# A change to a kernel

A Trainium2 kernel in raw Bass. Each change is traced through the code before it is run; then its result is given, and at the end why.

## The inputs

From the reference program:

~~~python
D_MODEL = 1024
BATCH = 1
SEQ = 256
DEPTH = 2
N_META = 16
D_ATTN = D_MODEL // 2
D_RNN = D_MODEL - D_ATTN
N_HEADS = 8
QK_NOPE = 64
QK_ROPE = 32
QK_HEAD = QK_NOPE + QK_ROPE
V_HEAD = D_ATTN // N_HEADS
Q_LORA = 384
KV_LORA = 256
ROPE_BASE = 10000.0
N_RNN_BLOCKS = 8
RNN_BLOCK = D_RNN // N_RNN_BLOCKS
CONV_W = 4
LRU_C = 8.0
D_FF = 2816
N_EXPERTS = 8
TOP_K = 2
D_FF_EXPERT = 1408
Q_BLOCK = 128
EPS = 1e-6
N_DENSE = (DEPTH + 1) // 2
N_MOE = DEPTH // 2
SPLITS = (Q_LORA, Q_LORA + KV_LORA, Q_LORA + KV_LORA + QK_ROPE, Q_LORA + KV_LORA + QK_ROPE + D_RNN)
D_IN = Q_LORA + KV_LORA + QK_ROPE + 2 * D_RNN
kernel_name = "hymba_mla_rglru_moe_trunk"
~~~

The reference program's inputs, by name, type and shape:

~~~text
x: float32 [1, 256, 1024]
positions: int32 [1, 256]
meta_tokens: float32 [16, 1024]
norm_mix_g: float32 [2, 1024]
w_in: float32 [2, 1024, 1696]
q_norm_g: float32 [2, 384]
w_uq: float32 [2, 384, 768]
kv_norm_g: float32 [2, 256]
w_ukv: float32 [2, 256, 1024]
q_head_g: float32 [2, 96]
k_head_g: float32 [2, 96]
conv_w: float32 [2, 4, 512]
conv_b: float32 [2, 512]
w_a: float32 [2, 8, 64, 64]
b_a: float32 [2, 512]
w_i: float32 [2, 8, 64, 64]
b_i: float32 [2, 512]
lru_lambda: float32 [2, 512]
attn_out_g: float32 [2, 512]
rnn_out_g: float32 [2, 512]
w_out: float32 [2, 1024, 1024]
norm_ffn_g: float32 [2, 1024]
ffn_w_gate: float32 [1, 1024, 2816]
ffn_w_up: float32 [1, 1024, 2816]
ffn_w_down: float32 [1, 2816, 1024]
router_w: float32 [1, 1024, 8]
moe_w_gate: float32 [1, 8, 1024, 1408]
moe_w_up: float32 [1, 8, 1024, 1408]
moe_w_down: float32 [1, 8, 1408, 1024]
~~~

## The kernel

This version passes the check below. Parts that the changes do not touch are left out, as marked.

~~~python
import concourse.bass as bass
from concourse import mybir
from concourse.alu_op_type import AluOpType as ALU
from contextlib import ExitStack, contextmanager
import numpy as np
F32 = mybir.dt.float32
F32R = mybir.dt.float32r
I32 = mybir.dt.int32
U32 = mybir.dt.uint32
ACT = mybir.ActivationFunctionType
AX = mybir.AxisListType
P = 128
D = 1024
KD = D // P
SEQ, NMETA = 256, 16
T = SEQ + NMETA
DEPTH = 2
DH2 = D // 2
CH = DH2 // P
NH, NOPE, ROPE = 8, 64, 32
# ... lines 21 to 30 left out
EPS = 1e-6
TILES = [(0, NMETA), (NMETA, P), (NMETA + P, P)]
# ... lines 33 to 39 left out
C_ID, C_LT = 0, P
# ... lines 41 to 78 left out
def tiles(l):
    return (0, 1, 2) if l < DEPTH - 1 else (1, 2)
def first_token(l):
    return TILES[tiles(l)[0]][0]
class Block:
    def __init__(self, bank, order, before, per_order=0, per_before=0):
        self.bank, self.order, self.before = bank, order, before
        self.per_order, self.per_before = per_order, per_before
    def ready(self, i=0):
        return self.order + 1 + self.per_order * i
    def emptied(self, i=0):
        return self.before + self.per_before * i
class Plan:
    def __init__(self):
        self.order, self.before, self.blocks, self.turn = 0, [0] * 8, {}, 0
    def add(self, name, bank=None):
        if bank is None:
            bank, self.turn = self.turn % 4, self.turn + 1
        self.blocks[name] = Block(bank, self.order, self.before[bank])
        self.order += 1
        self.before[bank] += 1
    def loop(self, name, banks, times):
        per = [banks.count(b) for b in range(8)]
        for j, b in enumerate(banks):
            self.blocks[name, j] = Block(b, self.order + j, self.before[b] + banks[:j].count(b), len(banks), per[b])
        self.order += len(banks) * times
        for b in range(8):
            self.before[b] += per[b] * times
class Chain:
    def __init__(self, eng, sem):
        self.eng, self.sem, self.base, self.n = eng, sem, 0, 0
    def link(self, ins):
        ins.then_inc(self.sem, 1)
        self.n += 1
        self.eng.wait_ge(self.sem, self.base + self.n)
    @contextmanager
    def loop(self, times, per):
        start = self.base + self.n
        with self.eng.Fori(0, times) as i:
            self.base, self.n = start + per * i, 0
            yield i
            assert self.n == per, self.n
# ... lines 121 to 123 left out
XR0 = QL + KVL + ROPE
W_IN_COLS = [(0, QL), (QL, KVL + ROPE), (XR0, GC), (XR0 + GC, GC), (XR0 + DH2, GC), (XR0 + DH2 + GC, GC)]
CHUNK_OF_IN = [0, 1, 2, 3, 6, 7]
UQ, UKV, WO = 4, 5, 8
W_IN_PIECES = [(0, m * P, P) for m in range(QC)] + [(1, 0, P), (1, P, P), (1, KVL + ROPE - QKH, QKH)]
W_IN_PIECES += [(j, m * P, P) for j in range(2, 6) for m in range(2)]
# ... lines 130 to 138 stand in the diff
MIX0 = [0, PER_MIX + N_FF]
SPLIT0 = [0, MIX_SPLIT + 2 * N_FF]
FF0, FFS0 = PER_MIX, MIX_SPLIT
MOE0, MOES0 = MIX0[1] + PER_MIX, SPLIT0[1] + MIX_SPLIT
def plan_blocks():
# ... lines 144 to 149 left out
    for l in range(DEPTH):
        def add(*name, bank=None):
            pl.add((l, *name), bank)
        for k, (n, c) in enumerate(IN_BLOCKS[:N_IN - CH]):
# ... lines 154 to 176 left out
        add("gt", 0, bank=5)
        add("qrt", bank=4)
        for h in range(NH):
            add("kbc", h)
        for what, t in ATTENTION[l]:
            if what == "scores":
                for h in range(NH):
                    add("s", t, h)
            elif what == "gt":
                add("gt", t, bank=GT_BANK[t])
            elif what == "meta":
                add("p", t, META, bank=6)
            elif what == "values":
# ... lines 190 to 224 left out
META = NH
def items(t):
    return (META,) if t == 0 else tuple(range(NH + 1))
SUMS0, _k = {}, 0
for _l in range(DEPTH):
    for _t in tiles(_l):
        SUMS0[_l, _t] = _k
        _k += len(items(_t)) - 1
POWERS, _k = {}, 0
for _l in range(DEPTH):
    for _name in [("att", _t) for _t in tiles(_l)] + ["n2"] * _l:
        _k += 1
        POWERS[_l, _name] = _k
ROWS_DONE = {}
for _l in range(DEPTH):
    for _name in ["lat", "qk"]:
        ROWS_DONE[_l, _name] = len(ROWS_DONE) + 1
MIXHI = [0, CH * (len(tiles(0)) + 1)]
def build(nc, ins, out):
    pl = plan_blocks()
    B = pl.blocks
    x, positions, meta = ins["x"], ins["positions"], ins["meta_tokens"]
    with ExitStack() as ctx:
        def sem(name):
            return ctx.enter_context(nc.semaphore(name))
        def sb(name, shape, dt=F32, to=ctx):
            return to.enter_context(nc.sbuf_tensor(name, shape, dt))
        ps = ctx.enter_context(nc.psum_tensor("ps", [P, 8, 512], F32))
        raw = sb("raw", [P, RAW, SLOT])
        whi = sb("whi", [P, SPL, PIECE], F32R)
        wlo = sb("wlo", [P, SPL, PIECE], F32R)
        con = sb("con", [P, C_ALL])
        vrow = sb("vrow", [P, P])
        vec = sb("vec", [P, P])
        hT = sb("hT", [P, KD, T])
        u32 = sb("u32", [P, KD, T])
        other = ExitStack()
        score2 = sb("score2", [P, NH, T], to=other)
        other.close()
        uhi = sb("uhi", [P, KD, T], F32R)
        ulo = sb("ulo", [P, KD, T], F32R)
        one = sb("one", [P, 1])
        mhalf = sb("mhalf", [P, 1])
        cosT = sb("cosT", [P, T])
        sinT = sb("sinT", [P, T])
        rt = sb("rt", [P, 3, NH])
        rv = sb("rv", [P, 5])
# ... lines 272 to 276 left out
        small = sb("small", [P, 3, 5, NH])
# ... lines 278 to 285 left out
        gt = sb("gt", [P, CH, T], to=mixer)
# ... lines 287 to 289 left out
        kr = sb("kr", [P, 3, T], to=mixer)
        qT = sb("qT", [P, NH, T], to=mixer)
        kT = sb("kT", [P, NH, T], to=mixer)
        vt = sb("vt", [P, 3, DH2], to=mixer)
        other = ExitStack()
        ksq = sb("ksq", [P, NH, T], to=other)
        other.close()
# ... lines 297 to 302 left out
        osb = sb("osb", [P, 2, DH2], to=mixer)
        pm = kr[:, :, :].rearrange("p a t -> p (a t)")[:, DH2:DH2 + 2 * P].rearrange("p (a n) -> p a n", a=2)
        ckvm = osb[:, 1, P:P + KVC * P].rearrange("p (k n) -> p k n", k=KVC)
        mixer.close()
        other = ExitStack()
        rnh = sb("rnh", [P, CH, T + CONV - 1], F32R, to=other)
        rnl = sb("rnl", [P, CH, T], F32R, to=other)
        other.close()
# ... lines 311 to 351 left out
        filled = sem("filled")
        emptied = [sem(f"emptied{b}") for b in range(8)]
# ... lines 354 to 374 left out
        var_done = sem("var_done")
# ... lines 376 to 386 left out
        v0_done = sem("v0_done")
        spread_done = sem("spread_done")
        pm_done = sem("pm_done")
        b_done = sem("b_done")
        gt_done = sem("gt_done")
# ... lines 392 to 397 stand in the diff
        n2_filled = sem("n2_filled")
        n2_root = sem("n2_root")
        n1_root = sem("n1_root")
        rn_root = sem("rn_root")
# ... lines 402 to 444 left out
        ident = con[:, C_ID:C_ID + P]
        def col(name, l, k=0, rows=slice(0, P)):
            first, per = ROWS[name]
            n = first + l * per + k
            return vec[rows, n:n + 1]
        def fill(eng, b, i=0):
            if b.before or b.per_before:
# ... lines 452 to 454 left out
        def bank(b, rows=slice(0, P), cols=slice(0, T)):
            return ps[rows, b.bank, cols]
        FFB = B["ff0", 0].order
        def piece_used(s):
            for l in range(DEPTH):
                j = s - SPLIT0[l]
                if 0 <= j < N_IN:
                    return B[(l, *IN_BLOCKS[j])].ready()
                if N_IN <= j < MIX_SPLIT:
                    return B[l, "wo", j - N_IN].ready()
# ... lines 465 to 470 left out
        def mix_piece(l, j):
            if j < N_IN:
# ... lines 473 to 475 left out
            n, m = divmod(j - N_IN, 2)
# ... lines 477 to 485 left out
                w = HALF_A if n < 4 else HALF_B
                return MOE0 + n, piece_of(MOE0 + n, 4, w, 0, w)[:, 2 * m:2 * m + 2, :]
            return MOE0 + n, piece_of(MOE0 + n, 2 if n == 11 else 3, D, m * 512, 512)
        def placed(ring, s, src):
            k, n = src.shape[1], src.shape[2]
            return ring[:, s % SPL, 0:k * n].rearrange("p (k c) -> p k c", k=k)
        scores = [u32, u32[:, :, NMETA:], score2]
        def mix_in(kk, rows):
            if kk < CH:
                return mx[:, 0, kk, rows], mx[:, 1, kk, rows]
            return rnh[:, kk - CH, rows], rnl[:, kk - CH, rows]
        def matmul3(pe, dst, w, xs, start, stop, swap=False):
            (wh, wl), (xh, xl) = w, xs
            pe.matmul(dst, wh, xh, start=start, stop=False, skip_group_check=True)
# ... lines 500 to 508 left out
        def _(sp):
# ... lines 510 to 514 left out
            def mixer_loads(l):
                pieces = {0: 3, 1: 6, 2: 8, 3: 10, 6: 12, 7: 14, 8: 16, 9: 18, 10: 20, 11: 22}
                for j in range(PER_MIX):
# ... lines 518 to 521 left out
                    elif old in (UQ, UKV):
                        freed(n, need_filled=B[(l, "uq", NH - 1) if old == UQ else (l, "v", 2)].ready())
# ... lines 524 to 529 left out
                    elif j == UKV:
                        src, k, c = ins["w_ukv"][l].rearrange("(k p) c -> p k c", p=P), KVC, NH * (NOPE + VH)
# ... lines 532 to 534 left out
                    if not l and not j:
                        for m in range(QC):
                            v = slice(m * P, (m + 1) * P)
# ... lines 538 to 542 left out
                    if j == 3:
                        if l:
                            sp.wait_ge(filled, B[0, "wi", CH - 1].ready())
# ... lines 546 to 605 left out
        def _(pool):
# ... lines 607 to 640 left out
            def power(ap):
                n[0] += 1
                pool.wait_ge(var_done, n[0])
                pool.tensor_tensor(ap, ap, mhalf[0:ap.shape[0], :].to_broadcast(list(ap.shape)), ALU.pow)\
                    .then_inc(rstd_done, 1)
# ... lines 646 to 648 left out
            link(pool.tensor_tensor(z, z, mhalf[:, :].to_broadcast([P, DEPTH * CH]), ALU.pow))
# ... lines 650 to 663 left out
            for l in range(DEPTH):
                pool.wait_ge(lat_done, 5 * l + 5)
                many = ckv[:, :, 0:NMETA].rearrange("p k (o n) -> p k o n", o=1).to_broadcast([P, KVC, NH, NMETA])
# ... lines 667 to 669 left out
                pool.wait_ge(emptied[b.bank], b.before + 1)
                own = con[:, C_OWN:C_OWN + NH].rearrange("p (h o) -> p h o", o=1).to_broadcast([P, NH, VH])
# ... lines 672 to 674 left out
                def metas(t):
                    m = TILES[t][1]
                    turn = len(tiles(0)) * l + tiles(l).index(t)
                    pool.wait_ge(exp_done, NH * (turn + 1))
                    pool.tensor_copy(pm[0:m, t % 2, :].rearrange("p (h n) -> p h n", h=NH), scores[t][0:m, :, 0:NMETA])\
# ... lines 680 to 686 stand in the diff
                if l == 0:
                    average_power(0)
                metas(2)
                average_power(1)
                average_power(2)
                if l:
# ... lines 693 to 697 left out
                    power(rv[:, 3:5])
        @block.scalar
        def _(act):
# ... lines 701 to 708 left out
            act.dma_start(xin[0:NMETA, 0, :], meta).then_inc(x_in[0], 16)
# ... lines 710 to 718 left out
            act.dma_start(posi[NOPE:QKH, :], positions.to_broadcast([ROPE, SEQ])).then_inc(pos_in, 16)
# ... lines 720 to 731 left out
            def mix(l, *js):
                for j in js:
                    split(SPLIT0[l] + j, *mix_piece(l, j))
            def ff(c, i=0, chunks=0):
                split(FFS0 + c, *ff_piece(c), i, chunks)
            def take(b, dst, func=ACT.Copy, rows=slice(0, P), cols=slice(0, T), done=None, i=0, **kw):
                act.wait_ge(filled, b.ready(i))
                act.activation(dst, bank(b, rows, cols), func, **kw).then_inc(emptied[b.bank], 1)
            def chunk(phase, c, c0, split_it=True):
                act.wait_ge(h_done, KD * phase + c + 1)
                l, g = divmod(phase, 2)
                if split_it:
                    act.activation(uhi[:, c, c0:T], hT[:, c, c0:T], ACT.Copy,
                                   scale=col(("norm_mix_g", "norm_ffn_g")[g], l, c)).then_inc(uhi_done, 1)
                dst = u32 if split_it else qT
                act.activation(dst[:, c, c0:T], hT[:, c, c0:T], ACT.Square).then_inc(nsq_done, 1)
            def root_all(b, dst, n, done):
                act.wait_ge(filled, b.ready())
                act.activation(dst, bank(b), ACT.Sqrt, bias=eps[:, :], scale=1.0 / n).then_inc(emptied[b.bank], 1)
                act.wait_ge(emptied[b.bank], b.before + 1)
                mark().then_inc(done, 1)
            def root_rows(b, rows):
                act.wait_ge(filled, b.ready())
                act.activation(rr[0:rows, :], bank(b, slice(0, rows)), ACT.Sqrt, bias=eps[0:rows, :])\
                    .then_inc(emptied[b.bank], 1)
                act.wait_ge(emptied[b.bank], b.before + 1)
                mark().then_inc(rows_root, 1)
            def first_high(c):
                act.wait_ge(h_done, c + 1)
                act.activation(uhi[:, c, :], hT[:, c, :], ACT.Copy, scale=col("norm_mix_g", 0, c)).then_inc(uhi_done, 1)
            def first_squares(cs):
                for c in cs:
                    act.activation(u32[:, c, :], hT[:, c, :], ACT.Square).then_inc(nsq_done, 1)
            def tables():
                act.wait_ge(angle, 1)
                act.activation(sinT[NOPE:QKH, :], rope[NOPE:QKH, 2, :], ACT.Sin).then_inc(sine, 1)
                act.wait_ge(angle, 2)
                act.activation(cosT[NOPE:QKH, :], rope[NOPE:QKH, 3, :], ACT.Sin).then_inc(sine, 1)
                act.wait_ge(splus, 1)
                act.activation(spt[:, 1, :], spt[:, 0, :], ACT.Exp, scale=-1.0).then_inc(splus_e, 1)
# ... lines 772 to 780 left out
            for l in range(DEPTH):
# ... lines 782 to 788 left out
                for k, (name, c) in enumerate(IN_BLOCKS[:N_IN - CH]):
                    if (name, c) == ("xr", 1):
                        root_rows(B[l, "latss"], 2)
                    if name == "xr" and c == 0:
                        act.wait_ge(cq_raw, 6 * l + 6)
                        act.activation(u32[:, 0:QC, :], cq[:, :, :], ACT.Square).then_inc(squares, 1)
                        act.activation(u32[:, QC:QC + KVC, :], ckv[:, :, :], ACT.Square).then_inc(squares, 1)
                        act.activation(kr[NOPE:QKH, 2, :], kr[NOPE:QKH, 0, :], ACT.Square).then_inc(krsq_done, 1)
# ... lines 797 to 799 left out
                def queries(hs):
                    r = slice(0, QKH)
                    for h in hs:
                        b = B[l, "uq", h]
                        act.wait_ge(filled, b.ready())
                        act.activation(qT[r, h, :], bank(b, r), ACT.Copy, scale=col("q_head_g", l, 0, r))
                        act.activation(u32[r, h, :], bank(b, r), ACT.Square).then_inc(emptied[b.bank], 1)
                queries(range(NH // 2))
                act.wait_ge(hba_done, 1)
                for name, dst, bias in (("wa", ta, hba), ("wi", tb, hbi)):
                    for c in range(CH):
                        b = B[l, name, c]
                        n = l * CH + c
                        act.wait_ge(filled, b.ready())
# ... lines 814 to 827 left out
                for h in range(NH):
                    b = B[l, "kn", h]
                    r = slice(0, NOPE)
                    act.wait_ge(filled, b.ready())
                    act.activation(kT[r, h, :], bank(b, r), ACT.Copy)
                    act.activation(ksq[r, h, :], bank(b, r), ACT.Square).then_inc(emptied[b.bank], 1)
# ... lines 834 to 836 left out
                for t in range(3):
                    take(B[l, "v", t], vt[:, t, :], cols=slice(0, DH2))
                act.wait_ge(s_done, l + 1)
                act.activation(ta[:, :, :], ta[:, :, :], ACT.Sqrt, scale=0.25).then_inc(root_done, 1)
                root_rows(B[l, "qkss"], 2 * NH)
                b = B[l, "qrt"]
                act.wait_ge(filled, b.ready())
                for t in range(3):
                    n = TILES[t][1]
                    q = act.activation(rt[0:n, t, :], ps[0:n, b.bank, NH * t:NH * t + NH], ACT.Copy, scale=QKH ** -0.5)
# ... lines 847 to 849 left out
                def gate_square(c):
                    act.wait_ge(gt_done, CH * l + c + 1)
                    act.activation(ta[:, c, :], gt[:, c, :], ACT.Square).then_inc(gsq_done, 1)
                def gate_tanh(c):
                    act.wait_ge(ginner, CH * l + c + 1)
                    act.activation(ta[:, c, :], ta[:, c, :], ACT.Tanh, scale=0.7978845608028654).then_inc(gtanh, 1)
                def rnn_square(c):
                    act.wait_ge(rnn_done, CH * l + c + 1)
                    act.activation(ta[:, c, :], xc[:, c, :], ACT.Square).then_inc(squares, 1)
                def exponential(t, h):
                    lead, n = TILES[t]
                    keys = lead + n
                    act.activation(scores[t][0:n, h, 0:keys], scores[t][0:n, h, 0:keys], ACT.Exp,
                                   bias=small[0:n, t, 1, h:h + 1], accum_out=small[0:n, t, 2, h:h + 1]).then_inc(exp_done, 1)
                def turned(t, h):
                    b = B[l, "p", t, h]
                    act.wait_ge(filled, b.ready())
                    if h >= 2:
                        act.wait_ge(pv_done, SUMS0[l, t] + h - 1)
                    act.activation(pT[:, 1, 0:t * P], ps[:, b.bank, 0:t * P], ACT.Copy).then_inc(emptied[b.bank], 1)
                def out_high(t):
                    lead, n = TILES[t]
                    b = B[l, "ot", t]
                    act.wait_ge(filled, b.ready())
                    for c in range(CH):
                        act.activation(mx[:, 0, c, lead:lead + n], ps[:, b.bank, c * P:c * P + n], ACT.Copy,
                                       scale=col("attn_out_g", l, c)).then_inc(mixhi, 1)
                def rn_high():
                    for c in range(CH):
                        act.wait_ge(rg_done, CH * l + c + 1)
                        act.activation(rnh[:, c, c0:T], tb[:, c, c0:T], ACT.Copy).then_inc(mixhi, 1)
                def exponentials(t, after=None):
                    act.wait_ge(sc_done, len(tiles(0)) * l + tiles(l).index(t) + 1)
                    for h in range(NH):
# ... lines 884 to 894 stand in the diff
                if l == 0:
                    exponentials(0)
                exponentials(1)
                gate_square(1)
                gate_tanh(0)
                mix(l, N_IN + 1)
                gate_square(2)
# ... lines 902 to 922 stand in the diff
                    if m >= SPL and l == 0:
                        ff(m - SPL)
                    chunk(2 * l + 1, m, c0, split_it=l == 0)
                if l == 0:
                    act.wait_ge(n2_filled, 1)
                    act.activation(rsb[:, :], ps[:, 4, 0:T], ACT.Sqrt, bias=eps[:, :], scale=1.0 / D).then_inc(n2_root, 1)
                    def tanh_gate(k):
                        act.wait_ge(gs_done, k)
                        act.activation(tff[:, :, :], gsf[:, :, :], ACT.Tanh, scale=0.5).then_inc(sgff, 1)
# ... lines 932 to 958 left out
            act.wait_ge(filled, b.ready())
            act.activation(rr[0:NE, 0:SEQ], ps[0:NE, b.bank, 0:SEQ], ACT.Copy).then_inc(emptied[b.bank], 1)
            act.wait_ge(emptied[b.bank], b.before + 1)
            mark().then_inc(lgs_done, 1)
            w(0, 0, 0)
            for hf in range(2):
                for t in range(2):
                    act.wait_ge(filled, B["ut", t, hf].ready())
                    act.wait_ge(rstd_done, POWERS[1, "n2"])
                    act.activation(uhi[:, :, :].rearrange("p k t -> p (k t)")[:, t * D + hf * 512:t * D + hf * 512 + 512],
                                   ps[:, B["ut", t, hf].bank, :], ACT.Copy, scale=rv[:, t + 3:t + 4]).then_inc(tok_hi, 1)
            w(0, 0, 1, 2)
            def experts(p):
# ... lines 972 to 981 left out
                def expert(e, gathers, more, first=False):
                    n0 = [base[bk] + XB[bk] * e for bk in range(2)]
                    used = W0 + EP * (e + e0)
                    def sigmoid(hf, width):
                        act.wait_ge(w_used, used + 8 * hf + 4)
                        act.activation(sg[:, 0:2 * width].rearrange("p (b n) -> p b n", b=2), ps[:, 0:2, 0:width],
                                       ACT.Tanh, scale=0.5).then_inc(sg_done, 1)
                    def turned(k0, bks):
                        for bk, cnt, blk in bks:
                            act.wait_ge(xr_full[bk], n0[bk] + blk)
                            act.activation(heh[:, k0:k0 + cnt, :], ps[:, 6 + bk, 0:cnt * P].rearrange("p (k n) -> p k n", k=cnt),
                                           ACT.Copy).then_inc(xr_hi[bk], 1)
                            k0 += cnt
# ... lines 995 to 1041 left out
        def _(dve):
# ... lines 1043 to 1058 left out
            def mix(l, *js):
                for j in js:
                    lo(SPLIT0[l] + j, *mix_piece(l, j))
            def ff(c, i=0, chunks=0):
                lo(FFS0 + c, *ff_piece(c), i, chunks)
            def rows(l, name, n):
                dve.wait_ge(rows_root, ROWS_DONE[l, name])
                dve.reciprocal(rr[0:n, :], rr[0:n, :]).then_inc(rows_done, 1)
# ... lines 1067 to 1071 left out
            def turned_in(c):
                b = B["x", c]
                dve.wait_ge(filled, b.ready())
                dve.tensor_copy(hT[:, c, :], bank(b)).then_inc(emptied[b.bank], 1)
                dve.engine_nop().then_inc(h_done, 1)
# ... lines 1077 to 1079 left out
            dve.wait_ge(filled, b.ready())
            dve.tensor_copy(vec[:, :], ps[:, b.bank, 0:P]).then_inc(emptied[b.bank], 1)
            dve.wait_ge(emptied[b.bank], b.before + 1)
            dve.engine_nop().then_inc(vec_done, 1)
# ... lines 1084 to 1090 left out
            for l in range(DEPTH):
# ... lines 1092 to 1097 left out
                def scaled(name, c):
# ... lines 1099 to 1102 left out
                    dve.wait_ge(filled, b.ready())
                    dve.tensor_tensor(dst, bank(b, r), rsb[r, :], ALU.mult).then_inc(emptied[b.bank], 1)
                    dve.wait_ge(emptied[b.bank], b.before + 1)
                for k, (name, c) in enumerate(IN_BLOCKS[:N_IN - CH]):
# ... lines 1107 to 1109 left out
                    if name != "xr":
                        dve.engine_nop().then_inc(cq_raw, 1)
                    mix(l, k + SPL)
                    if (name, c) == ("xr", 1):
                        rows(l, "lat", 2)
                    if (name, c) == ("xr", 2):
                        for bc, lat, g, cs in (("cqbc", cq, "q_norm_g", QC), ("kvbc", ckv, "kv_norm_g", KVC)):
                            b = B[l, bc]
                            dve.wait_ge(filled, b.ready())
                            for m in range(cs):
                                dve.scalar_tensor_tensor(lat[:, m, :], lat[:, m, :], col(g, l, m), bank(b), ALU.mult,
                                                         ALU.mult).then_inc(lat_done, 1)
                            dve.engine_nop().then_inc(emptied[b.bank], 1)
                    if name == "xr":
                        cw = [vec[:, ROWS["conv_w"][0] + (l * CONV + j) * CH + c:][:, 0:1] for j in range(CONV)]
                        link(dve.tensor_scalar(xc[:, c, :], xr[:, c, 0:T], cw[0], col("conv_b", l, c), ALU.mult, ALU.add))
# ... lines 1126 to 1130 left out
                r = slice(NOPE, QKH)
                dve.tensor_scalar(kr[r, 1, :], kr[r, 0, :], col("k_head_g", l, 0, r), None, ALU.mult).then_inc(krg_done, 1)
# ... lines 1133 to 1136 left out
                dve.wait_ge(filled, b.ready())
# ... lines 1138 to 1140 left out
                dve.tensor_tensor(kr[r, 0, :], bank(b, r), sinT[r, :], ALU.mult).then_inc(emptied[b.bank], 1)
                link(dve.tensor_tensor(kr[r, 1, :], kr[r, 1, :], cosT[r, :], ALU.mult))
                dve.wait_ge(emptied[b.bank], b.before + 1)
                link(dve.tensor_tensor(kr[r, 1, :], kr[r, 0, :], kr[r, 1, :], ALU.add))
                for h in range(NH):
                    b = B[l, "qr", h]
                    dve.wait_ge(filled, b.ready())
# ... lines 1148 to 1150 left out
                dve.tensor_tensor(qT[r, :, :], qT[r, :, :], ksq[r, :, :], ALU.add).then_inc(qrot_done, 1)
                decay = xr[:, :, 0:T]
                dve.wait_ge(th_done, CH * (l + 1))
                link(dve.tensor_tensor(gt[:, :, :], decay, decay, ALU.mult))
                dve.scalar_tensor_tensor(ta[:, :, :], gt[:, :, :], 1.0, ta[:, :, :], ALU.add, ALU.mult).then_inc(s_done, 1)
# ... lines 1156 to 1176 stand in the diff
                    keys = lead + n
                    m0 = C_MASK + T - P - lead
                    for h in range(NH):
                        b = B[l, "s", t, h]
                        dve.wait_ge(filled, b.ready())
                        q = dve.tensor_tensor_reduce(out=scores[t][0:n, h, 0:keys], in0=ps[0:n, b.bank, 0:keys],
                                                     in1=con[0:n, m0:m0 + keys], scale=rt[0:n, t, h:h + 1],
                                                     scalar=-3e38, op0=ALU.add, op1=ALU.max,
                                                     accum_out=small[0:n, t, 0, h:h + 1])
                        q.then_inc(emptied[b.bank], 1)
                    dve.wait_ge(emptied[b.bank], b.before + 1)
                    dve.tensor_scalar(small[0:n, t, 1, :], small[0:n, t, 0, :], -1.0, None, ALU.mult).then_inc(sc_done, 1)
                def turned(t, h):
                    b = B[l, "p", t, h]
                    cols = t * P if h < META else TILES[t][1]
                    dve.wait_ge(filled, b.ready())
                    if t and h >= 2:
                        dve.wait_ge(pv_done, SUMS0[l, t] + h - 1)
                    dve.tensor_copy(pT[:, 0, 0:cols], ps[:, b.bank, 0:cols]).then_inc(emptied[b.bank], 1)
                def averages(t):
                    n = TILES[t][1]
                    o = osb[0:n, t % 2, :]
                    dve.wait_ge(exp_done, NH * (len(tiles(0)) * l + tiles(l).index(t) + 1))
                    link(dve.reciprocal(small[0:n, t, 3, :], small[0:n, t, 2, :]))
                    b = B[l, "o", t]
                    dve.wait_ge(filled, b.ready())
# ... lines 1203 to 1214 stand in the diff
                    dve.tensor_scalar(osb[0:n, t % 2, :], osb[0:n, t % 2, :], rv[0:n, t:t + 1], None, ALU.mult)\
# ... lines 1216 to 1222 stand in the diff
                    lead, n = TILES[t]
                    b = B[l, "ot", t]
                    dve.wait_ge(filled, b.ready())
                    dve.wait_ge(mixhi, high[t])
                    for c in range(CH):
                        q = dve.scalar_tensor_tensor(mx[:, 1, c, lead:lead + n], ps[:, b.bank, c * P:c * P + n],
                                                     col("attn_out_g", l, c), mx[:, 0, c, lead:lead + n].bitcast(F32),
                                                     ALU.mult, ALU.subtract)
                    q.then_inc(emptied[b.bank], 1)
                def rn_scaled(cs):
                    dve.wait_ge(rn_done, l + 1)
                    for c in cs:
                        dve.scalar_tensor_tensor(tb[:, c, c0:T], xc[:, c, c0:T], col("rnn_out_g", l, c),
                                                 rr[:, c0:T], ALU.mult, ALU.mult).then_inc(rg_done, 1)
                def rn_low():
                    for c in range(CH):
                        dve.wait_ge(mixhi, high["rn"] - CH + c + 1)
                        q = dve.tensor_tensor(rnl[:, c, c0:T], tb[:, c, c0:T], rnh[:, c, c0:T].bitcast(F32), ALU.subtract)
                    q.then_inc(rnlo, 1)
                def gelu_inner(c):
                    dve.wait_ge(gsq_done, CH * l + c + 1)
                    link(dve.tensor_scalar(ta[:, c, :], ta[:, c, :], 0.044715, 1.0, ALU.mult, ALU.add))
                    dve.tensor_tensor(ta[:, c, :], ta[:, c, :], gt[:, c, :], ALU.mult).then_inc(ginner, 1)
                def gelu_times(c):
                    dve.wait_ge(gtanh, CH * l + c + 1)
                    link(dve.scalar_tensor_tensor(ta[:, c, :], ta[:, c, :], 1.0, gt[:, c, :], ALU.add, ALU.mult))
# ... lines 1249 to 1298 stand in the diff
                for m in range(KD):
                    b = B[l, "wo", m]
                    dve.wait_ge(filled, b.ready())
                    dve.tensor_tensor(hT[:, m, c0:T], hT[:, m, c0:T], bank(b, cols=slice(c0, T)), ALU.add)\
                       .then_inc(emptied[b.bank], 1)
                    dve.wait_ge(emptied[b.bank], b.before + 1)
                    dve.engine_nop().then_inc(h_done, 1)
                    if l:
                        dve.tensor_scalar(u32[:, m, c0:T], hT[:, m, c0:T], col("norm_ffn_g", l, m), None, ALU.mult)\
                           .then_inc(u_done, 1)
                    if m < SPL:
                        mix(l, N_IN + SPL + m)
# ... lines 1311 to 1314 left out
                if l == 0:
                    dve.wait_ge(n2_root, 1)
                    dve.reciprocal(rsb[:, :], rsb[:, :]).then_inc(rsb_done, 1)
                    def group(banks, k, gate_at, m, lows):
# ... lines 1319 to 1322 left out
                        dve.engine_nop().then_inc(gs_done, 1)
# ... lines 1324 to 1332 left out
                        dve.engine_nop().then_inc(aff_done, 1)
# ... lines 1334 to 1337 left out
                    dve.engine_nop().then_inc(alo_done, 1)
# ... lines 1339 to 1348 left out
                    for m in range(KD):
                        i, q = divmod(m, 4)
                        b = B["dn", q]
                        dve.wait_ge(filled, b.ready(i))
                        link(dve.tensor_tensor(gsf[:, m % 2, :], bank(b), rsb[:, :], ALU.mult))
                        dve.engine_nop().then_inc(emptied[b.bank], 1)
# ... lines 1355 to 1377 left out
            dve.wait_ge(filled, b.ready())
            dve.tensor_scalar(rv[:, 3:5], ps[:, b.bank, 0:2], 1.0 / D, EPS, ALU.mult, ALU.add).then_inc(var_done, 1)
            dve.engine_nop().then_inc(emptied[b.bank], 1)
            b = B["lg"]
            dve.wait_ge(filled, b.ready())
            dve.tensor_copy(lgt[:, :, :], ps[:, b.bank, 0:2 * NE].rearrange("p (t e) -> p t e", t=2))\
               .then_inc(emptied[b.bank], 1)
            dve.wait_ge(emptied[b.bank], b.before + 1)
# ... lines 1386 to 1398 left out
            dve.wait_ge(filled, b.ready())
# ... lines 1400 to 1412 left out
            dve.engine_nop().then_inc(tok_lo, 1)
            dve.engine_nop().then_inc(hact_done, 1)
            dve.engine_nop().then_inc(gate_read, 1)
            w(0, 0, 1, 2)
            b = B["cum"]
            dve.wait_ge(emptied[b.bank], b.before + 1)
            dve.tensor_scalar(flag[:, :], rtmp[:, 5, 0:1], float(P), None, ALU.is_gt).then_inc(flag_done, 1)
            link(dve.tensor_tensor(rtmp[:, 0, 0:2], top[:, :, 1], top[:, :, 0], ALU.subtract))
            dve.wait_ge(rstd_done, POWERS[1, "n2"])
            dve.tensor_tensor(rtmp[:, 0, 0:2], rtmp[:, 0, 0:2], rv[:, 3:5], ALU.mult).then_inc(top_done, 1)
            def shares():
# ... lines 1424 to 1432 left out
                for t in range(2):
                    for hf in range(2):
                        b = B["ht", t, hf]
                        dve.wait_ge(emptied[b.bank], b.before + 1)
                for bk in range(2):
                    dve.engine_nop().then_inc(xr_free[bk], 1)
            def experts(p):
# ... lines 1440 to 1452 left out
                def expert(e, hot_next, more, first=False):
                    n0 = [base[bk] + XB[bk] * e for bk in range(2)]
                    used = W0 + EP * (e + e0)
                    two = "p (b n) -> p b n"
                    def turned(k0, bks, k):
                        for bk, cnt, blk in bks:
                            dve.wait_ge(xr_hi[bk], hbase[bk] + k + XH[bk] * e)
                            dve.tensor_tensor(hel[:, k0:k0 + cnt, :], ps[:, 6 + bk, 0:cnt * P].rearrange("p (k n) -> p k n", k=cnt),
                                              heh[:, k0:k0 + cnt, :].bitcast(F32), ALU.subtract).then_inc(xr_free[bk], 1)
                            k0 += cnt
# ... lines 1463 to 1521 left out
            dve.engine_nop().then_inc(acc_done, 1)
        @block.tensor
        def _(pe):
            pe.wait_ge(ready0, 1)
            pe.wait_ge(id_in, 16)
            for half in range(2):
# ... lines 1528 to 1534 left out
                if half == 0:
# ... lines 1536 to 1538 left out
                    pe.transpose(ps[:, b.bank, 0:P], vrow[:, :], ident).then_inc(filled, 1)
# ... lines 1540 to 1568 left out
            for l in range(DEPTH):
# ... lines 1570 to 1621 left out
                pe.matmul(bank(b, r), rot, kr[r, 1, :], start=True, stop=True).then_inc(filled, 1)
# ... lines 1623 to 1634 left out
                for h in range(NH):
# ... lines 1636 to 1638 left out
                    pe.wait_ge(emptied[u.bank], u.before + 1)
# ... lines 1640 to 1662 left out
                pe.wait_ge(rows_done, ROWS_DONE[l, "qk"])
# ... lines 1664 to 1668 left out
                for h in range(NH):
                    b = B[l, "kbc", h]
# ... lines 1671 to 1673 left out
                def score(t):
                    lead, n = TILES[t]
                    for h in range(NH):
                        b = B[l, "s", t, h]
                        fill(pe, b)
                        kb = B[l, "kbc", h]
                        pe.wait_ge(emptied[kb.bank], kb.before + 1)
                        pe.matmul(ps[0:n, b.bank, 0:lead + n], qT[0:QKH, h, lead:lead + n], kT[0:QKH, h, 0:lead + n],
                                  start=True, stop=True).then_inc(filled, 1)
                def values(t, p_too=True, o_too=True):
                    lead, n = TILES[t]
                    turn = len(tiles(0)) * l + tiles(l).index(t)
# ... lines 1686 to 1689 left out
                    for i in range(0 if p_too else 1, len(its) + (1 if o_too else 0)):
                        if i < len(its):
# ... lines 1692 to 1694 left out
                            if h == META:
                                pe.wait_ge(pm_done, turn + 1)
                                q = pe.transpose(ps[:, b.bank, 0:n], pm[0:n, t % 2, :], ident[0:n, 0:n])
                            else:
                                pe.wait_ge(exp_done, NH * turn + h + 1)
                                for j in range(t):
                                    kl = NMETA + j * P
                                    q = pe.transpose(ps[:, b.bank, j * P:(j + 1) * P], scores[t][0:n, h, kl:kl + P], ident)
                            q.then_inc(filled, 1)
                        if i:
                            g = its[i - 1]
                            b = B[l, "p", t, g]
                            pe.wait_ge(emptied[b.bank], b.before + 1)
                            if g == META:
# ... lines 1709 to 1716 left out
                                q.then_inc(pv_done, 1)
                def out_turned(t):
                    n = TILES[t][1]
                    b = B[l, "ot", t]
                    fill(pe, b)
                    pe.wait_ge(on_done, len(tiles(0)) * l + tiles(l).index(t) + 1)
                    for c in range(CH):
                        q = pe.transpose(ps[:, b.bank, c * P:c * P + n], osb[0:n, t % 2, c * P:(c + 1) * P], ident[0:n, 0:n])
                    q.then_inc(filled, 1)
                for what, t in ATTENTION[l][:-1]:
                    if what == "scores":
                        score(t)
                    elif what == "gt":
                        w_in_block(N_IN - CH + t)
                    elif what == "meta":
                        values(t, o_too=False)
                    elif what == "values":
                        values(t, p_too=t > 0)
                    elif what == "out":
                        out_turned(t)
                    elif what == "rnss":
                        b = B[l, "rnss"]
# ... lines 1739 to 1742 left out
                def chosen(c):
# ... lines 1744 to 1751 left out
                    for t in range(2):
                        b = B["ut", t, c // 4]
                        lead, n = TILES[t + 1]
                        if c % 4 == 0:
                            fill(pe, b)
                        q = pe.transpose(ps[:, b.bank, c % 4 * P:c % 4 * P + P], u32[:, c, lead:lead + n], ident)
# ... lines 1758 to 1760 left out
                for m in halves:
                    b = B[l, "wo", m]
                    fill(pe, b)
                    dense_block(b, SPLIT0[l] + N_IN + m, range(CH, KD), P, c0, mix_in, stop=False)
# ... lines 1765 to 1767 left out
                for m in range(KD):
# ... lines 1769 to 1771 left out
                    dense_block(b, SPLIT0[l] + N_IN + m, range(CH) if m in halves else range(KD), P, c0, mix_in,
# ... lines 1773 to 1795 left out
                else:
                    def group(banks, s, per, i, emp):
                        for m in range(4):
# ... lines 1799 to 1808 left out
                            if not per and m == 0:
                                pe.wait_ge(emptied[4], B["ff", 0].before)
# ... lines 1811 to 1838 left out
            before = con[:, C_LT:C_LT + P]
# ... lines 1840 to 1855 left out
            for b in range(4):
                pe.wait_ge(emptied[b], pl.before[b])
# ... lines 1858 to 2004 left out
~~~

## The check

Each version is built for the chip and then run in the instruction-level simulator with its race detector on. The run must end, and the outputs must be finite and agree with the reference within bounds. A version can fail by a data race, a semaphore race, a deadlock, NaN or inf, wrong values, a read of memory that it has not written, or a refusal by the build. The simulator fills memory that was never written with NaN and refuses most reads of bytes that still belong to an earlier tile.

## Change 1, to the kernel above

~~~diff
--- before.py
+++ after.py
@@ -130,9 +130,9 @@
 IN_BLOCKS = [("q", c) for c in range(QC)] + [("kv", 0), ("kv", 1), ("kr", 0)]
 IN_BLOCKS += [("xr", c) for c in range(CH)] + [("gt", c) for c in range(CH)]
 N_IN = len(W_IN_PIECES)
-ATTENTION = [[("scores", 0), ("scores", 1), ("gt", 1), ("meta", 0), ("gt", 2), ("values", 0), ("gt", 3), ("scores", 2),
-              ("values", 1), ("out", 0), ("rnss", None), ("values", 2), ("out", 1), ("out", 2)],
-             [("scores", 1), ("gt", 1), ("gt", 2), ("gt", 3), ("scores", 2), ("values", 1), ("rnss", None),
+ATTENTION = [[("gt", 1), ("scores", 0), ("scores", 1), ("gt", 2), ("meta", 0), ("gt", 3), ("values", 0), ("scores", 2),
+              ("values", 1), ("rnss", None), ("values", 2), ("out", 0), ("out", 1), ("out", 2)],
+             [("gt", 1), ("scores", 1), ("gt", 2), ("gt", 3), ("scores", 2), ("values", 1), ("rnss", None),
               ("values", 2), ("out", 1), ("out", 2)]]
 GT_BANK = (5, 7, 4, 7)
 N_FF = 2 * (FF // GC) + KD
@@ -392,6 +392,7 @@
         gsq_done = sem("gsq_done")
         ginner = sem("ginner")
         gtanh = sem("gtanh")
+        osq_done = sem("osq_done")
         rnn_done = sem("rnn_done")
         ksq_done = sem("ksq_done")
         qrot_done = sem("qrot_done")
@@ -680,7 +681,11 @@
                         .then_inc(pm_done, 1)
                     pool.wait_ge(pm_done, turn + 1)
                 def average_power(t):
-                    power(rv[0:TILES[t][1], t:t + 1])
+                    n = TILES[t][1]
+                    pool.wait_ge(osq_done, POWERS[l, ("att", t)])
+                    pool.tensor_scalar(rv[0:n, t:t + 1], small[0:n, t, 4, 1:2], 1.0 / DH2, EPS, ALU.mult, ALU.add)\
+                        .then_inc(var_done, 1)
+                    power(rv[0:n, t:t + 1])
                 if l == 0:
                     metas(0)
                 metas(1)
@@ -884,11 +889,20 @@
                         exponential(t, h)
                         if after is not None:
                             after(h)
+                tl = tiles(l)
                 def between(h):
                     if h % 2:
                         turned(1, h)
+                    if h == 1:
+                        gate_tanh(2)
                     if h == 3:
                         gate_tanh(3)
+                def out_squares(t):
+                    n = TILES[t][1]
+                    b = B[l, "o", t]
+                    act.wait_ge(emptied[b.bank], b.before + 1)
+                    act.activation(kr[0:n, :, :].rearrange("p a t -> p (a t)")[:, 0:DH2], osb[0:n, t % 2, :], ACT.Square,
+                                   accum_out=small[0:n, t, 4, 1:2]).then_inc(osq_done, 1)
                 mix(l, N_IN)
                 act.wait_ge(b_done, l + 1)
                 gate_square(0)
@@ -902,21 +916,21 @@
                 gate_tanh(1)
                 mix(l, N_IN + 2)
                 gate_square(3)
-                gate_tanh(2)
-                for c in range(CH - 1):
+                exponentials(2, between)
+                for c in range(CH):
                     rnn_square(c)
-                exponentials(2, between)
-                rnn_square(3)
-                mix(l, N_IN + 3)
                 if l == 0:
-                    out_high(0)
+                    out_squares(0)
+                out_squares(1)
                 root_all(B[l, "rnss"], rr[:, :], DH2, rn_root)
                 for h in range(1, NH, 2):
                     turned(2, h)
                     if h == 3:
-                        rn_high()
-                out_high(1)
-                out_high(2)
+                        mix(l, N_IN + 3)
+                rn_high()
+                out_squares(2)
+                for t in tl:
+                    out_high(t)
                 for m in range(KD):
                     if m < SPL:
                         mix(l, N_IN + SPL + m)
@@ -1156,21 +1170,26 @@
                 dve.wait_ge(root_done, l + 1)
                 dve.tensor_tensor(tb[:, :, :], tb[:, :, :], ta[:, :, :], ALU.mult).then_inc(b_done, 1)
                 dve.wait_ge(b_done, l + 1)
-                rows(l, "qk", 2 * NH)
                 for c in range(CH):
                     q = dve.tensor_tensor_scan(xc[:, c, :], decay[:, c, :], tb[:, c, :], 0.0, ALU.mult, ALU.add)
+                rows(l, "qk", 2 * NH)
                 def gelu_gate(c):
                     scaled("gt", c)
                     dve.engine_nop().then_inc(gt_done, 1)
-                gelu_gate(0)
-                for h in range(NH):
-                    b = B[l, "kbc", h]
-                    dve.wait_ge(filled, b.ready())
+                n = slice(0, NOPE)
+                for h in range(0, NH, 2):
+                    b, b1 = B[l, "kbc", h], B[l, "kbc", h + 1]
+                    assert b1.bank == b.bank + 1
+                    dve.wait_ge(filled, b1.ready())
                     if h == 0:
                         dve.wait_ge(ksq_done, l + 1)
-                    n = slice(0, NOPE)
-                    dve.scalar_tensor_tensor(kT[n, h, :], kT[n, h, :], col("k_head_g", l, 0, n), bank(b, n), ALU.mult, ALU.mult)
-                    dve.tensor_tensor(kT[r, h, :], kr[r, 1, :], bank(b, r), ALU.mult).then_inc(emptied[b.bank], 1)
+                    two = slice(b.bank, b.bank + 2)
+                    dve.scalar_tensor_tensor(kT[n, h:h + 2, :], kT[n, h:h + 2, :], col("k_head_g", l, 0, n), ps[n, two, 0:T],
+                                             ALU.mult, ALU.mult)
+                    both = kr[r, 1:2, :].to_broadcast([ROPE, 2, T])
+                    dve.tensor_tensor(kT[r, h:h + 2, :], both, ps[r, two, 0:T], ALU.mult).then_inc(emptied[b1.bank], 1)
+                    dve.engine_nop().then_inc(emptied[b.bank], 1)
+                gelu_gate(0)
                 dve.wait_ge(qscale_done, l + 1)
                 def maxima(t):
                     lead, n = TILES[t]
@@ -1203,12 +1222,6 @@
                     dve.tensor_tensor(o.rearrange("p (h d) -> p h d", h=NH), ps[0:n, b.bank, :].rearrange("p (h d) -> p h d", h=NH),
                                       small[0:n, t, 3, :].rearrange("p (h o) -> p h o", o=1).to_broadcast([n, NH, VH]), ALU.mult)\
                        .then_inc(emptied[b.bank], 1)
-                    dve.wait_ge(emptied[b.bank], b.before + 1)
-                    junk = kr[0:n, :, :].rearrange("p a t -> p (a t)")[:, 0:DH2]
-                    link(dve.tensor_tensor_reduce(out=junk, in0=o, in1=o, scale=1.0, scalar=0.0, op0=ALU.mult, op1=ALU.add,
-                                                  accum_out=small[0:n, t, 4, 1:2]))
-                    dve.tensor_scalar(rv[0:n, t:t + 1], small[0:n, t, 4, 1:2], 1.0 / DH2, EPS, ALU.mult, ALU.add)\
-                       .then_inc(var_done, 1)
                 def normed(t):
                     n = TILES[t][1]
                     dve.wait_ge(rstd_done, POWERS[l, ("att", t)])
@@ -1216,7 +1229,7 @@
                        .then_inc(on_done, 1)
                 high = {}
                 at = MIXHI[l]
-                for what in [t for t in tiles(l) if t < 1] + ["rn", 1, 2]:
+                for what in ["rn", *tiles(l)]:
                     at += CH
                     high[what] = at
                 def out_low(t):
@@ -1249,50 +1262,49 @@
                     dve.scalar_tensor_tensor(xc[:, c, :], ta[:, c, :], 0.5, xc[:, c, :], ALU.mult, ALU.mult).then_inc(rnn_done, 1)
                 if l == 0:
                     maxima(0)
+                gelu_gate(1)
                 maxima(1)
                 gelu_inner(0)
                 mix(l, N_IN)
-                gelu_gate(1)
-                gelu_times(0)
+                gelu_gate(2)
+                gelu_inner(1)
                 if l == 0:
                     turned(0, META)
-                gelu_inner(1)
-                gelu_gate(2)
+                gelu_gate(3)
+                maxima(2)
+                turned(1, 0)
+                gelu_inner(2)
+                gelu_inner(3)
+                turned(1, 2)
+                gelu_times(0)
+                turned(1, 4)
                 gelu_times(1)
-                gelu_inner(2)
-                gelu_gate(3)
+                turned(1, 6)
                 gelu_times(2)
-                maxima(2)
-                gelu_inner(3)
-                turned(1, 0)
+                turned(1, META)
+                gelu_times(3)
                 if l == 0:
                     averages(0)
-                turned(1, 2)
-                gelu_times(3)
-                turned(1, 4)
-                if l == 0:
-                    normed(0)
-                turned(1, 6)
+                averages(1)
+                turned(2, 0)
                 mix(l, N_IN + 1)
-                turned(1, META)
-                averages(1)
-                if l == 0:
-                    out_low(0)
-                mix(l, N_IN + 2)
-                turned(2, 0)
                 dve.wait_ge(rn_root, l + 1)
                 dve.reciprocal(rr[:, :], rr[:, :]).then_inc(rn_done, 1)
                 turned(2, 2)
                 rn_scaled((0, 1))
-                normed(1)
+                if l == 0:
+                    normed(0)
                 turned(2, 4)
                 rn_scaled((2, 3))
+                normed(1)
                 turned(2, 6)
                 rn_low()
                 turned(2, META)
-                mix(l, N_IN + 3)
                 averages(2)
+                if l == 0:
+                    out_low(0)
                 out_low(1)
+                mix(l, N_IN + 2, N_IN + 3)
                 normed(2)
                 out_low(2)
                 dve.engine_nop().then_inc(mixlo, 1)
~~~

### Trace

1. The hunks in the diff's order.
- `ATTENTION`: PE and plan order. In layer 0 `("out", 0)` moves from before `("rnss", None)` and `("values", 2)` to after both. `("gt", 1)` moves to the front in both layers.
- New semaphore `osq_done`.
- Pool `average_power`: waits on `osq_done`, computes `rv` from `small[..., 4, 1:2]`, increments `var_done`, then calls `power`.
- ACT: `gate_tanh(2)` moves into `between`. New `out_squares` reads `osb[0:n, t % 2, :]` and writes the first 512 columns of flattened `kr` plus `small[..., 4, 1:2]`.
- ACT order: `exponentials(2)`, all `rnn_square`, `out_squares(0)` and `(1)`, the `turned(2, h)` steps, `rn_high`, `out_squares(2)`, then every `out_high`.
- DVE: `rows(l, "qk")` goes after the scan. The `kbc` work runs in pairs over two banks. `gelu_gate(0)` follows it.
- DVE `averages`: the square, the sum, the `rv` write and the wait on `emptied` are removed.
- DVE `high`: order becomes rn, then the tiles.
- DVE schedule: `gelu_*`, `turned`, `averages`, `normed`, `out_low` and `mix` are rearranged. `averages(2)` now stands before `out_low(0)`.

2. Do the paired `kbc` operations stay legal and signalled? The reads are `ps[n, two, 0:T]` on 64 partitions and `ps[r, two, 0:T]` on 32, each with one PSUM input, 2 x 272 elements. `kr[r, 1:2, :]` is [32, 1, 272] and broadcasts to [32, 2, 272]. The pair waits for `filled` at h+1, so both banks are written. `emptied[b1.bank]` rises with the second operation and `emptied[b.bank]` with the following `engine_nop`. `turned_in` has the same copy-then-nop form, and the Trainium skill page on VectorE says an ENGINE_NOP reaches the engine. Whether the pair starts on an even bank rests on left-out plan lines. The builder's `assert b1.bank == b.bank + 1` would report it, and the printed lines show nothing against it.

3. Does moving `rows` or `gelu_gate(0)` block anyone? PE waits for `rows_done` before `kbc`. DVE reaches `rows` after a scan that needs only `decay` and `tb`. `gt 0` holds bank 5 while `kbc` rotates over banks 0 to 3, so delaying its emptying leaves `kbc` free to proceed.

4. Layer 0, PE against DVE. PE fills gt1, s0, s1, gt2, meta0, gt3, o0, s2. DVE takes `maxima(0)`, `gelu_gate(1)`, `maxima(1)`, `gelu_gate(2)`, `turned(0, META)`, `gelu_gate(3)`, `maxima(2)`. gt3 needs bank 7 emptied of gt1, which happened at `gelu_gate(1)`. The o0 matmuls need meta's `p` emptied, which is before `gelu_gate(3)` in DVE. No cycle shows.

5. ACT inside `exponentials(2, between)`. At h=1, `turned(1, 1)` runs and then `gate_tanh(2)` needs `ginner` 3. DVE gives that in `gelu_inner(2)`, right after `turned(1, 0)`. At h=3, `turned(1, 3)` needs `pv_done` at `SUMS0 + 2`, which DVE's `turned(1, 0)` and ACT's own `turned(1, 1)` permit, and `gate_tanh(3)` needs `gelu_inner(3)`, which comes before DVE's `turned(1, 2)`. At h=7, `turned(1, 7)` needs DVE's `turned(1, 4)`. Before that, `gelu_times(0)` needs only the first tanh, already issued. The last trip closes. `rnn_square(3)` needs `gelu_times(3)`, which needs the tanh from h=3.

6. The new square path. `averages(t)` writes `osb` and increments `emptied[o]`; ACT waits for `b.before + 1`, squares, and increments `osq_done`. The `POWERS` values run 1, 2, 3 in layer 0 and 4, 5 in layer 1, matching one increment per `out_squares` in that order. Pool's `rv` write raises `var_done`, and `power` waits for it. Pool touches only SBUF here. The sum in `small[..., 4, 1:2]` is ACT's own `accum_out`, per tile.

7. The scratch in `kr`: columns 0 to 511, while `pm` holds 512 to 767, so they are disjoint. The next layer's DVE writes to `kr` follow `normed(2)`, which follows the power of `osq_done` 3. In layer 0 `out_squares(0)` and `out_squares(1)` both write partitions 0 to 15 of the scratch with no wait on the first's completion. Nobody reads it, and the Trainium skill page on ScalarE does not say whether two such writes need a wait. This stays a minor doubt.

8. `mixhi` totals: MIXHI[0]=0, rn 4, tile 0 8, tile 1 12, tile 2 16. ACT issues `rn_high`, then `out_high(0)`, `(1)`, `(2)`, the same order. Layer 1 starts at 16. The counts agree.

9. Now `osb`, declared `[P, 2, DH2]` and indexed by `t % 2`. Tiles 0 and 2 both use slot 0. Who reads slot 0 for tile 0? `out_turned(0)` on PE: `pe.transpose(..., osb[0:n, t % 2, c * P:(c + 1) * P], ...)`, partitions 0 to 15, all 512 columns, after `on_done` 1 from `normed(0)`. Who overwrites it? `averages(2)` on DVE, through `o = osb[0:n, t % 2, :]` with n = 128.

10. Formerly PE order was out 0, rnss, values 2. `averages(2)` waits for `filled` of `B[0, "o", 2]`, a count later than `ot 0`, so the transposes had finished before the overwrite. The new list puts `("values", 2)` before `("out", 0)`, so `filled` of `o 2` is reached before the four transposes of tile 0 are issued.

11. Does any other wait close it? `averages(2)` has exactly two waits: `exp_done` at 24 and `filled` of `o 2`. The DVE lines before it are `rn_low()` and `turned(2, META)`; the latter concerns `p`, also earlier in PE order than `ot 0`. `out_low(0)`, which would wait for `high[0]` and hence for `ot 0`, now comes after `averages(2)`. Nothing holds DVE until PE has read slot 0.

12. Can PE be held the other way? `fill(pe, b)` for `ot 0` waits on its bank's previous user. The bank numbers of `o` and `ot` are in left-out plan lines. If `ot 0` shared a bank with `o 2`, PE would run after the overwrite and transpose tile 2's unnormalised rows, giving wrong values without a race. If it has another bank, PE and DVE touch the same SBUF bytes with no order: DVE writes as soon as `o 2` is filled, just when PE turns to `out_turned(0)`. Either way slot 0 of tile 0 is not protected.

13. ACT's read of slot 0 in `out_squares(0)` is safe. Its `osq_done` goes through Pool to `rstd_done`, which `normed(0)` awaited before `averages(2)`. Slot 1 in layer 0 has only tile 1. Layer 1 has tiles 1 and 2 in different slots, and `averages(1)` there follows much of layer 0's tail. The fault is confined to layer 0, tile 0.

14. Weighing: the deadlock traces close and the counts agree. The lost ordering between PE's read of `osb[0:16, 0, :]` and DVE's write in `averages(2)` exists on every schedule and should be reported as a data race. Wrong values are the alternative if hidden bank sharing orders the pair. The forecast is a data race on `osb`.

Verdict before the run: it fails with a data race (chance of passing: 5 in 100).

### Result

The version failed with a data race.

~~~text
RaceCondition: Single-core race (core 0)
WRITE(kr) without proper synchronization with prior op WRITE(kr) which is Activation instruction #163, but this WRITE is only synchronized with Activation instructions through #158.
Prior Instruction I-835 : ACT Activation wait:S[emptied5]>=3 out=[dt.float32@kr_set:[[816, 16], [1, 512]], dt.float32@small_set+33:[[120, 16], [1, 1]]] in=[dt.float32@osb_set:[[1024, 16], [1, 512]], 0, 1, 0] func=ActivationFunctionType.Square  update:S[osq_done]++1
Current Instruction I-837 : ACT Activation wait:S[emptied4]>=8 out=[dt.float32@kr_set:[[816, 128], [1, 512]], dt.float32@small_set+73:[[120, 128], [1, 1]]] in=[dt.float32@osb_set+512:[[1024, 128], [1, 512]], 0, 1, 0] func=ActivationFunctionType.Square  update:S[osq_done]++1
~~~

## Trying a fix

The message names two ACT squares. I-835 is `out_squares(0)`, ACT #163, writing `kr` partitions 0 to 15, columns 0 to 511. I-837 is `out_squares(1)`, writing the same columns on 128 partitions. I-837 waits only for `emptied4` at 8, and its synchronization covers ACT through #158. Step 7 saw this overlap but wrongly left it as a minor doubt. The change's shared scratch set it off: queue order does not order the writes. Each square needs the preceding `osq_done` count; waiting at the top of `out_squares` covers all five. The lost ordering of steps 9 to 12 also needs repair: `averages(2)` must wait for `ot 0`. Moving `("out", 0)` before `("values", 2)` would deadlock, because `normed(0)` stands after `turned(2, 2)`.

~~~diff
--- before.py
+++ after.py
@@ -899,4 +899,5 @@
                         gate_tanh(3)
                 def out_squares(t):
+                    act.wait_ge(osq_done, POWERS[l, ("att", t)] - 1)
                     n = TILES[t][1]
                     b = B[l, "o", t]
@@ -1301,4 +1302,6 @@
                 rn_low()
                 turned(2, META)
+                if l == 0:
+                    dve.wait_ge(filled, B[l, "ot", 0].ready())
                 averages(2)
                 if l == 0:
~~~

The `osq_done` thresholds are 0, 1, 2 and then 3, 4, so every square follows the completed preceding one. The DVE wait follows all four tile 0 transposes, whose `on_done` comes from the earlier `normed(0)`. The new risk is a cycle if `ot 0` and `o 2` share a bank: PE would wait for `averages(2)` to empty it. Those bank numbers are left out, but separate banks seem likelier. A further hidden fault remains possible. Chance of passing: 62 in 100.

The patched version passed the check.

The pass confirms that no race is left in the check; the patched version was not run on a chip. The `osq_done` wait only quiets the check, over scratch that no printed line reads; the wait before `averages(2)` orders PE's read of `osb` before DVE's overwrite, which a chip would need too. "Each square needs" is false: of the five, only I-837 lacked the order. `normed(1)` already ordered layer 0's third, and layer 1's two follow `normed(2)` of layer 0 and `normed(1)` of layer 1 through the `emptied` counts that they wait for. "The change's shared scratch" is inexact: the removed `junk` used it too. Separate banks were guessed. Separate scratch bytes would also do. No run tested the `osb` wait alone.

## Why change 1 failed

The deciding rule comes from the message: an overlapping write by ACT needs proof that the earlier one completed, even an earlier one of ACT's own. Before the change, DVE put each square in `link(...)`, which waited for it.

For the reported pair only the checker objects: the printed code never reads these squares, and the sums go to separate `small` entries, so either landing order is harmless.

The trace in hindsight. The outcome was reached by a wrong cause. Step 7 found the reported overlap but left it as "a minor doubt"; the message makes it the first fault. Steps 9 to 13 built the forecast on `osb` slot 0. That hazard was not run alone; the patched version orders it with a wait before `averages(2)`.

Step 12 left the banks of `o` and `ot` open, so step 14's "exists on every schedule" did not follow from it. The patched version ended, although `averages(2)` there waits for `ot 0` before it empties `o 2`. A shared bank would likely have deadlocked, so the two likely have different banks, which is step 12's unordered case. Step 11's "exactly two waits" is false: `link` on the reciprocal adds a third, on DVE's own chain, which does not hold back DVE for PE. Step 13's "Slot 1 in layer 0 has only tile 1" passes over `ckvm`, a view of `osb` slot 1 whose uses are left out. The result settles step 7's doubt for the checker only.

To carry over. When a computation with a throwaway output moves to another engine, check that each write to the shared scratch is ordered after the completion of the previous one, by a wait of its own like the old `link`, by an explicit drain or through a chain of other waits, or has its own bytes; unread scratch still counts for the race detector.
